# A change to a kernel

A Trainium2 kernel in raw Bass. Each change is traced through the code before it is run; then its result is given, and at the end why.

## The inputs

From the reference program:

~~~python
D_MODEL = 1024
BATCH = 1
SEQ = 512
DEPTH = 2
CHUNK = 64
N_MIXERS = 4
GROUP_W = D_MODEL // N_MIXERS
RET_HEADS = 4
RET_DIM = GROUP_W // RET_HEADS
SWA_Q_HEADS = 4
SWA_KV_HEADS = 2
SWA_DIM = GROUP_W // SWA_Q_HEADS
SWA_WINDOW = 128
SWA_PREV_CHUNKS = SWA_WINDOW // CHUNK - 1
MLA_HEADS = 4
MLA_NOPE = GROUP_W // MLA_HEADS
MLA_ROPE = MLA_NOPE // 2
MLA_V = GROUP_W // MLA_HEADS
MLA_Q_RANK = 3 * GROUP_W // 4
MLA_KV_RANK = GROUP_W // 2
QBLOCK = 128
S5_GROUP_CH = 16
S5_GROUPS = GROUP_W // S5_GROUP_CH
S5_STATE = 64
XA_HEADS = 4
XA_DIM = D_MODEL // XA_HEADS
MEM_TOKENS = 256
PEER_HEADS = 8
PEER_NKEYS = 128
PEER_EXPERTS = PEER_NKEYS * PEER_NKEYS
PEER_TOPK = 16
PEER_HALF = 128
PEER_BLOCK = 128
ROPE_THETA = 10000.0
EPS = 1e-6
NEG = -1e30
RET_COLS = 4 * RET_HEADS * RET_DIM
SWA_COLS = SWA_Q_HEADS * SWA_DIM + 2 * SWA_KV_HEADS * SWA_DIM
MLA_COLS = MLA_Q_RANK + MLA_KV_RANK + MLA_ROPE
S5_COLS = GROUP_W
N_IN = RET_COLS + SWA_COLS + MLA_COLS + S5_COLS
~~~

The reference program's inputs, by name, type and shape:

~~~text
x: float32 [1, 512, 1024]
mem: float32 [1, 256, 1024]
positions: int32 [1, 512]
g_mix: float32 [2, 1024]
w_in: float32 [2, 1024, 2144]
swa_sinks: float32 [2, 4]
swa_gq: float32 [2, 64]
swa_gk: float32 [2, 64]
mla_g_cq: float32 [2, 192]
mla_g_ckv: float32 [2, 128]
mla_w_uq: float32 [2, 192, 384]
mla_w_ukv: float32 [2, 128, 512]
mla_gq: float32 [2, 96]
mla_gk: float32 [2, 96]
s5_a_re: float32 [2, 16, 64]
s5_a_im: float32 [2, 16, 64]
s5_log_dt: float32 [2, 16]
s5_b_re: float32 [2, 16, 64, 16]
s5_b_im: float32 [2, 16, 64, 16]
s5_c_re: float32 [2, 16, 16, 64]
s5_c_im: float32 [2, 16, 16, 64]
s5_d: float32 [2, 256]
s5_w_glu: float32 [2, 256, 512]
g_out: float32 [2, 1024]
w_out: float32 [2, 1024, 1024]
g_xa: float32 [2, 1024]
g_mem: float32 [2, 1024]
xa_wq: float32 [2, 1024, 1024]
xa_wk: float32 [2, 1024, 1024]
xa_wv: float32 [2, 1024, 1024]
xa_wo: float32 [2, 1024, 1024]
xa_gq: float32 [2, 256]
xa_gk: float32 [2, 256]
g_ffn: float32 [2, 1024]
peer_wq: float32 [2, 1024, 2048]
peer_keys: float32 [2, 8, 2, 128, 128]
peer_u: float32 [2, 16384, 1024]
peer_v: float32 [2, 16384, 1024]
~~~

## The kernel

This version passes the check below. Parts that the changes do not touch are left out, as marked.

~~~python
import math
import numpy as np
import concourse.bass as bass
from concourse import mybir
from contextlib import ExitStack
F32 = mybir.dt.float32
I32 = mybir.dt.int32
U32 = mybir.dt.uint32
F32R = mybir.dt.float32r
ALU = mybir.AluOpType
ACT = mybir.ActivationFunctionType
AX = mybir.AxisListType
P = 128
DM = 1024
SEQ = 512
# ... lines 16 to 18 left out
KT = DM // P
TT = SEQ // P
HD = 64
NH = 4
MEM = 256
MT = MEM // P
Q_RANK, KV_RANK, ROPE = 192, 128, 32
MD = HD + ROPE
XD = 256
PH, TOPK, NKEY = 8, 16, 128
EPS = 1e-6
# ... lines 30 to 34 left out
C_CQ, C_CKV, C_KR = 1536, 1728, 1856
# ... lines 36 to 42 left out
        at = 0
# ... lines 44 to 51 left out
        self.t1, self.t2 = (take(TT, 8, HD // 2).rearrange("p (t h d) -> p t h d", t=TT, h=8) for n in range(2))
class Tally:
    def __init__(self):
        self.n = 0
    def one(self):
        self.n += 1
        return 1
def bcast(ap, axis, n):
    v = ap.unsqueeze(axis)
    shape = list(v.shape)
    shape[axis] = n
    return v.to_broadcast(shape)
# ... lines 64 to 99 left out
def rotate(e, done, tl, o1, o2, x1, x2, c, s, t1, t2):
    e.tensor_tensor(t1, x1, c, ALU.mult).then_inc(done, tl.one())
    e.tensor_tensor(t2, x2, s, ALU.mult).then_inc(done, tl.one())
    e.wait_ge(done, tl.n)
    e.tensor_tensor(o1, t1, t2, ALU.subtract).then_inc(done, tl.one())
    e.wait_ge(done, tl.n)
    e.tensor_tensor(t1, x1, s, ALU.mult).then_inc(done, tl.one())
    e.tensor_tensor(t2, x2, c, ALU.mult).then_inc(done, tl.one())
    e.wait_ge(done, tl.n)
    e.tensor_tensor(o2, t1, t2, ALU.add).then_inc(done, tl.one())
    e.wait_ge(done, tl.n)
def norm_scalar(e, tiles, junk, ss, ms, squares_ready, to_root, rooted, loads=()):
    for t in range(len(tiles) + 1):
# ... lines 113 to 119 left out
        if t:
            e.wait_ge(to_root, t)
            e.activation(ms[:, t - 1:t], ms[:, t - 1:t], ACT.Sqrt).then_inc(rooted, 1)
def norm_vector(e, done, tl, tiles, gains, xn, ss, ms, rs, squares_ready, to_root, rooted, rows_ready, loads=()):
    for t in range(len(tiles) + 1):
        if t < len(tiles):
            e.wait_ge(squares_ready, t + 1)
            e.tensor_scalar(ms[:, t:t + 1], ss[:, t:t + 1], 1.0 / DM, EPS, ALU.mult, ALU.add).then_inc(to_root, 1)
# ... lines 128 to 156 left out
class Stream:
    RAW, SPLIT = 4, 4
    def __init__(self, k, name, ctx, sems, blocks):
# ... lines 160 to 163 left out
        self.rounded, self.split, self.used = sems[0:3]
        self.loaded = sems[3:3 + self.RAW]
# ... lines 166 to 175 left out
    def round_block(self, e, b, pe_jobs, lo=0, hi=KT):
# ... lines 177 to 186 left out
    def low_block(self, e, b, lo=0, hi=KT):
# ... lines 188 to 192 left out
    def multiply(self, e, b, high, low, columns, owners, freed, pe_jobs, ready=None):
# ... lines 194 to 254 left out
def attend_vector(e, k, units, base, owners, done, tl, pe_jobs, vector_freed, s_ring, m, negm, sums, rsum, esink,
                  s_ready, p_ready, sink_ready):
    for s in range(len(units) + O_LAG):
        if s < len(units):
# ... lines 259 to 264 left out
            if u.mask is None:
                e.tensor_scalar(dst, src, u.scale, None, ALU.mult).then_inc(vector_freed, 1)
            else:
                e.scalar_tensor_tensor(out=dst, in0=src, scalar=u.scale, in1=u.mask, op0=ALU.mult, op1=ALU.add).then_inc(vector_freed, 1)
            e.wait_ge(vector_freed, owners[:n + 1].count("V"))
            e.tensor_reduce(m[:, s:s + 1], dst, AX.X, ALU.max).then_inc(done, tl.one())
# ... lines 271 to 276 left out
        if 0 <= w < len(units):
            u, at = units[w], slice(w, w + 1)
            e.wait_ge(p_ready, w + 1)
            if u.sink is not None:
                e.wait_ge(sink_ready, sum(v.sink is not None for v in units[:w + 1]))
# ... lines 282 to 285 left out
        if w >= 0:
# ... lines 287 to 289 left out
            e.tensor_scalar(u.out, k.bank[n % 8][:, 0:u.width], rsum[:, w:w + 1], None, ALU.mult).then_inc(vector_freed, 1)
def attend_scalar(e, k, units, base, pe_jobs, scalar_freed, s_ring, p_ring, pt_ring, negm, sums, esink,
                  s_ready, p_ready, sink_ready):
    for s in range(len(units) + T_LAG):
        if s < len(units):
# ... lines 295 to 297 left out
            if u.sink is not None:
                e.activation(esink[:, s:s + 1], u.sink, ACT.Exp, bias=negm[:, s:s + 1]).then_inc(sink_ready, 1)
# ... lines 300 to 311 left out
def projection(k, z, y, uT, s5, pre):
    nc, i = k.nc, k.i
    squares_ready, to_root, rooted, rows_ready, pe_jobs, vector_freed, scalar_freed, g_loaded, \
        par_loaded, vec, dt_ready, exp_ready, adt_ready, angle_ready, sine_ready, unit_ready, highs = k.sems[:17]
    cb_loaded = k.sems[25]
# ... lines 317 to 319 left out
    with ExitStack() as c:
# ... lines 321 to 324 left out
        stream = Stream(k, "m_w", c, k.sems[18:25], [(w_in, col, n, 8 + 4 * b, 4 if b < 4 else 2) for b, (col, n) in enumerate(blocks)])
        are, aim, dt, adt, th, red, cred, den, nr, t1, t2 = (k.sb("s5_" + n, [P, 8], ctx=c, filled=False) for n in
# ... lines 327 to 331 left out
        with nc.Block() as block:
# ... lines 333 to 343 left out
            def _(e):
                norm_scalar(e, [k.x_sb[:, t, :] for t in range(TT)], q1[:, 0:4, :].rearrange("p a b -> p (a b)"),
                            ss, ms, squares_ready, to_root, rooted)
# ... lines 347 to 366 left out
            def _(e):
                tl = Tally()
                done = vec
                e.wait_ge(g_loaded, 16)
                norm_vector(e, done, tl, [k.x_sb[:, t, :] for t in range(TT)], [g] * TT, xn, ss, ms, rs,
                            squares_ready, to_root, rooted, rows_ready)
                for n in range(8):
                    low_part(e, n, k, quarter(hh, n % 4, n // 4), quarter(hl, n % 4, n // 4), highs, n + 1, vector_freed)
# ... lines 375 to 378 left out
                reduce_angle(e, done, tl, th[:, :], ti[:, :], t1[:, :], red[:, :])
                half_pi_minus_abs(e, done, tl, red[:, :], cred[:, :])
                e.sem_inc(angle_ready)
                e.tensor_tensor(den[:, :], are[:, :], are[:, :], ALU.mult).then_inc(done, tl.one())
                e.tensor_tensor(t1[:, :], aim[:, :], aim[:, :], ALU.mult).then_inc(done, tl.one())
                e.wait_ge(done, tl.n)
                e.tensor_tensor(den[:, :], den[:, :], t1[:, :], ALU.add).then_inc(done, tl.one())
# ... lines 386 to 394 left out
                e.tensor_tensor(t1[:, :], nr[:, :], are[:, :], ALU.mult).then_inc(done, tl.one())
                e.tensor_tensor(t2[:, :], th[:, :], aim[:, :], ALU.mult).then_inc(done, tl.one())
                e.wait_ge(done, tl.n)
                e.tensor_tensor(t1[:, :], t1[:, :], t2[:, :], ALU.add).then_inc(done, tl.one())
                e.wait_ge(done, tl.n)
                e.tensor_tensor(s5.zr[:, :], t1[:, :], den[:, :], ALU.mult).then_inc(done, tl.one())
                e.wait_ge(done, tl.n)
                e.tensor_tensor(t1[:, :], th[:, :], are[:, :], ALU.mult).then_inc(done, tl.one())
                e.tensor_tensor(t2[:, :], nr[:, :], aim[:, :], ALU.mult).then_inc(done, tl.one())
                e.wait_ge(done, tl.n)
                e.tensor_tensor(t1[:, :], t1[:, :], t2[:, :], ALU.subtract).then_inc(done, tl.one())
                e.wait_ge(done, tl.n)
                e.tensor_tensor(s5.zi[:, :], t1[:, :], den[:, :], ALU.mult).then_inc(done, tl.one())
# ... lines 408 to 416 left out
                while n < SEQ:
                    pr, pi = (bcast(pw[:, at + x, :], 2, n) for x in range(2))
# ... lines 419 to 444 left out
                e.tensor_tensor(c1, cr, bcast(s5.zr[:, :], 2, P), ALU.mult).then_inc(done, tl.one())
                e.tensor_tensor(c2, ci, bcast(s5.zi[:, :], 2, P), ALU.mult).then_inc(done, tl.one())
# ... lines 447 to 450 left out
                e.tensor_tensor(c1, cr, bcast(nzi[:, :], 2, P), ALU.mult).then_inc(done, tl.one())
                e.tensor_tensor(c2, ci, bcast(nzr[:, :], 2, P), ALU.mult).then_inc(done, tl.one())
# ... lines 453 to 461 left out
            def _(e):
# ... lines 463 to 467 left out
                halves = {0: (vector_freed, 4), 4: (vector_freed, 8)}
# ... lines 469 to 471 left out
def s5_scan(k, z, uT, y, s5, pre):
    nc = k.nc
    o_loaded, pe_jobs, vec, w_done, bu_read, d_ready, gelu_ready, sig_ready, y_done, g_done, \
        lat_squared, lat_to_root, lat_rooted, lat_inverted, lat_made = k.sems[:15]
    with ExitStack() as c:
# ... lines 477 to 485 left out
        with nc.Block() as block:
# ... lines 487 to 514 left out
            def _(e):
                tl = Tally()
                done = vec
                for j in range(8):
# ... lines 519 to 539 left out
                    if j == 1:
                        e.wait_ge(lat_squared, 2 * TT)
                        for at, n in ((0, Q_RANK), (TT, KV_RANK)):
                            e.tensor_scalar(lst[:, at:at + TT], lst[:, at:at + TT], 1.0 / n, EPS, ALU.mult, ALU.add).then_inc(lat_to_root, 1)
# ... lines 544 to 546 left out
                x = z[:, :, 0:512].rearrange("p t (h two d) -> p t h two d", h=8, two=2)
                o_ = pre.rot.rearrange("p t h (two d) -> p t h two d", two=2)
                x1, x2 = x[:, :, :, 0, :], x[:, :, :, 1, :]
                cc, ss = bcast(k.cos[:, :, :], 2, 8), bcast(k.sin[:, :, :], 2, 8)
                e.wait_ge(o_loaded, 32)
                for q in range(2):
                    u, v, dst, op = ((cc, ss, o_[:, :, :, 0, :], ALU.subtract), (ss, cc, o_[:, :, :, 1, :], ALU.add))[q]
                    if q:
                        e.wait_ge(done, tl.n)
                    e.tensor_tensor(pre.t1, x1, u, ALU.mult).then_inc(done, tl.one())
                    e.tensor_tensor(pre.t2, x2, v, ALU.mult).then_inc(done, tl.one())
                    if q == 0:
                        e.wait_ge(done, tl.n)
                        e.tensor_tensor(dst, pre.t1, pre.t2, op).then_inc(done, tl.one())
# ... lines 561 to 563 left out
                    if q:
                        e.wait_ge(done, tl.n)
                        e.tensor_tensor(dst, pre.t1, pre.t2, op).then_inc(done, tl.one())
# ... lines 567 to 580 left out
            def _(e):
                for t in range(TT):
                    e.activation(sig[:, t, 0:Q_RANK], z[:, t, C_CQ:C_CKV], ACT.Square, accum_out=lst[:, t:t + 1]).then_inc(lat_squared, 1)
                    e.activation(yg[:, t // 2, t % 2 * KV_RANK:(t % 2 + 1) * KV_RANK], z[:, t, C_CKV:C_KR], ACT.Square,
# ... lines 585 to 588 left out
                for t in range(TT):
                    e.activation(pre.lat[:, t, 0:Q_RANK], z[:, t, C_CQ:C_CKV], ACT.Copy, scale=lrs[:, t:t + 1]).then_inc(lat_made, 1)
                    e.activation(pre.lat[:, t, Q_RANK:], z[:, t, C_CKV:C_KR], ACT.Copy, scale=lrs[:, TT + t:TT + t + 1]).then_inc(lat_made, 1)
                for q in range(2):
                    e.wait_ge(d_ready, q + 1)
                    e.activation(yg[:, q, :], a1[:, :] if q else a2[:, :], ACT.Gelu_apprx_tanh).then_inc(gelu_ready, 1)
                for t in range(TT):
                    e.wait_ge(pe_jobs, 16 + t + 1)
                    e.activation(sig[:, t, :], k.bank[t][:, GW:2 * GW], ACT.Sigmoid).then_inc(sig_ready, 1)
        k.section_ends()
def mixers(k, z, y, pre):
# ... lines 600 to 606 stand in the diff
    widths = [SEQ - P * j for j in range(TT)]
    starts = [sum(widths[:j]) for j in range(TT)]
    NW, HALF = 6, ROPE // 2
    with ExitStack() as c:
        def sb(name, shape, dt=F32):
            return k.sb("a_" + name, shape, dt, ctx=c, filled=False)
        gw, gq, gk = sb("gw", [P, NW * HD]), sb("gq", [P, MD]), sb("gk", [P, MD])
        gcq, gckv, sinks = sb("gcq", [P, 2]), sb("gckv", [P, 1]), sb("sinks", [P, NH])
        mask_w, mask_m, mask_r = sb("mask_w", [P, 2 * P]), sb("mask_m", [P, P]), sb("mask_r", [P, NH, SEQ])
        ident_r, mask_wr, mask_mr = sb("ident_r", [P, P], F32R), sb("mask_wr", [P, 2 * P], F32R), sb("mask_mr", [P, P], F32R)
        wuq, wukv = sb("wuq", [P, 2, NH * MD]), sb("wukv", [P, 512])
        lat, rot, t1, t2 = pre.lat, pre.rot, pre.t1, pre.t2
        turned = sb("turned", [P, 2 * NH, SEQ])
        rT = mT = turned
        shared = sb("shared", [P, NH * sum(widths)])
        sm = shared[:, :].rearrange("p (h w) -> p h w", h=NH)
# ... lines 623 to 626 left out
        qk = sb("qk", [P, TT, NW, HD])
        qr = sb("qr", [P, TT, NW, HD])
        st = sb("st", [P, TT, NW])
        scale, nscale, nsinks = sb("scale", [P, 2, TT, NH]), sb("nscale", [P, 2, TT, NH]), sb("nsinks", [P, NH])
        latT = sb("latT", [P, 3, SEQ])
        mq, kf = sb("mq", [P, TT, NH, MD]), sb("kf", [P, TT, NH, MD])
        kv = sb("kv", [P, TT, 512])
# ... lines 634 to 640 stand in the diff
            for t in range(TT):
                lo = max(0, t - 1) if kind == 0 else 0
                nk = t + 1 - lo
                some = max(1, 512 // (nk * P)) if nk < 3 else 1
                for h in range(0, NH, some):
                    pieces.append((kind, t, lo, nk, list(range(h, min(h + some, NH)))))
        def column(kind, t, h):
            return 16 * kind + NH * t + h
        def scores_of(p, x):
            kind, t, lo, nk, heads = pieces[p]
            at = heads.index(x) * nk * P
            return k.bank[2 + p % RING][:, at:at + nk * P]
        def group_of(p):
            return TT * pieces[p][0] + pieces[p][1]
        def ends_group(p):
# ... lines 656 to 662 stand in the diff
                e.tensor_tensor(turns[:, n, :, :, :], u, v, ALU.mult).then_inc(done, tl.one())
            e.wait_ge(done, tl.n)
            e.tensor_tensor(x1, turns[:, 0, :, :, :], turns[:, 1, :, :, :], ALU.subtract).then_inc(done, tl.one())
            e.tensor_tensor(x2, turns[:, 2, :, :, :], turns[:, 3, :, :, :], ALU.add).then_inc(done, tl.one())
        with nc.Block() as block:
            @block.sync
            def _(e):
                for name, dst in (("swa_g", gw), ("mla_gq", gq), ("mla_gk", gk), ("mla_gcq", gcq), ("mla_gckv", gckv),
                                  ("swa_sinks", sinks)):
                    e.dma_start(dst[:, :], k.at(name)).then_inc(p_loaded, 16)
                wq = k.at("mla_w_uq")
                e.dma_start(wuq[:, 0, :], wq[0:P, :]).then_inc(w_loaded, 16)
                e.dma_start(wuq[0:HD, 1, :], wq[P:Q_RANK, :]).then_inc(w_loaded, 16)
                e.dma_start(wukv[:, :], k.at("mla_w_ukv")).then_inc(w_loaded, 16)
                e.dma_start(mask_r[:, :, :], k.i["c_ret"]).then_inc(m_loaded, 16)
                e.dma_start(mask_w[:, :], k.i["c_window"]).then_inc(m_loaded, 16)
# ... lines 679 to 719 stand in the diff
                settle()
                e.tensor_tensor(hst[:, 16:32].rearrange("p (t h) -> p t h", t=TT), hst[:, 16:32].rearrange("p (t h) -> p t h", t=TT),
# ... lines 722 to 733 stand in the diff
                rq = hrs[:, 0:16].rearrange("p (t h) -> p t h", t=TT)
                e.tensor_scalar(scale[:, 1, :, :], rq, MD ** -0.5, None, ALU.mult).then_inc(done, tl.one())
                e.tensor_scalar(nscale[:, 1, :, :], rq, -MD ** -0.5, None, ALU.mult).then_inc(done, tl.one())
# ... lines 737 to 753 stand in the diff
                e.tensor_reduce(mu[:, :], o[:, :, :], AX.X, ALU.add).then_inc(done, tl.one())
                settle()
                e.tensor_scalar(mu[:, :], mu[:, :], 1.0 / HD, None, ALU.mult).then_inc(done, tl.one())
                settle()
                e.tensor_tensor(cen[:, :, :], o[:, :, :], bcast(mu[:, :], 2, HD), ALU.subtract).then_inc(done, tl.one())
                settle()
                e.tensor_tensor(sq[:, :, :], cen[:, :, :], cen[:, :, :], ALU.mult).then_inc(done, tl.one())
                settle()
                e.tensor_reduce(var[:, :], sq[:, :, :], AX.X, ALU.add).then_inc(done, tl.one())
                settle()
                e.tensor_scalar(var[:, :], var[:, :], 1.0 / HD, EPS, ALU.mult, ALU.add).then_inc(to_root, 1)
                e.wait_ge(rooted, 3)
                e.reciprocal(rs[:, :], var[:, :]).then_inc(done, tl.one())
                settle()
                e.tensor_tensor(sq[:, :, :], cen[:, :, :], bcast(rs[:, :], 2, HD), ALU.mult).then_inc(done, tl.one())
                settle()
# ... lines 770 to 772 left out
                settle()
                for p in range(len(pieces) + O_LAG):
                    if p < len(pieces):
                        kind, t, lo, nk, heads = pieces[p]
# ... lines 777 to 779 left out
                        e.tensor_reduce(m[:, some], k.bank[2 + p % RING][:, 0:len(heads) * nk * P].rearrange("p (h n) -> p h n", h=len(heads)),
                                        AX.X, ALU.max).then_inc(done, tl.one())
                        settle()
                        if kind == 0:
                            e.tensor_tensor(negm[:, some], m[:, some], nscale[:, kind, t, per], ALU.mult).then_inc(done, tl.one())
                            settle()
                            e.tensor_tensor(negm[:, some], negm[:, some], nsinks[:, per], ALU.min).then_inc(limited, 1)
                            if ends_group(p):
                                whole = slice(column(kind, t, 0), column(kind, t, NH))
                                e.wait_ge(limited, p + 1)
                                e.tensor_tensor(esink[:, whole], sinks[:, :], negm[:, whole], ALU.add).then_inc(sink_ready, 1)
# ... lines 791 to 793 left out
                    if w >= 0 and ends_group(w):
                        kind, t, lo, nk, heads = pieces[w]
                        whole = slice(column(kind, t, 0), column(kind, t, NH))
                        e.wait_ge(raised, w + 1)
                        if kind == 0:
                            e.wait_ge(sink_raised, t + 1)
                            e.tensor_tensor(sums[:, whole], sums[:, whole], esink[:, whole], ALU.add).then_inc(done, tl.one())
                            settle()
                        e.reciprocal(rsum[:, whole], sums[:, whole]).then_inc(done, tl.one())
                        settle()
                        e.wait_ge(weighed, w + 1)
                        e.tensor_tensor(y[:, t, 1 + kind, :].rearrange("p (h d) -> p h d", h=NH),
                                        k.bank[group_of(w) % 2][:, 0:GW].rearrange("p (h d) -> p h d", h=NH),
                                        bcast(rsum[:, whole], 2, HD), ALU.mult).then_inc(divided, 1)
            @block.scalar
            def _(e):
                e.activation(qr[:, :, :, :].rearrange("p t h d -> p t (h d)"), wz, ACT.Square).then_inc(squares_made, 1)
# ... lines 811 to 813 left out
                e.wait_ge(to_root, 1)
                e.activation(st[:, :, :], st[:, :, :], ACT.Sqrt).then_inc(rooted, 1)
                e.wait_ge(m_loaded, 48)
# ... lines 817 to 820 left out
                for n in range(J_UP, J_RS):
                    e.wait_ge(pe_jobs, n + 1)
                    t = (n - J_UP) // 2
                    if (n - J_UP) % 2 == 0:
                        src = k.bank[n % 8][:, 0:NH * MD].rearrange("p (h d) -> p h d", h=NH)
                        e.activation(mq[:, t, :, :], src, ACT.Copy)
                        e.activation(kf[:, t, :, :], src, ACT.Square).then_inc(scalar_freed, 1)
                    else:
                        e.activation(kv[:, t, :], k.bank[n % 8][:, :], ACT.Copy)
                        src = k.bank[n % 8][:, :].rearrange("p (h two d) -> p h two d", two=2, h=NH)[:, :, 0, :]
                        e.activation(cen[:, NH * t:NH * (t + 1), :], src, ACT.Square).then_inc(scalar_freed, 1)
                e.wait_ge(to_root, 2)
                e.activation(hst[:, :], hst[:, :], ACT.Sqrt).then_inc(rooted, 1)
                for n in range(J_WIN, J_RV):
                    e.wait_ge(pe_jobs, n + 1)
                    e.activation(wT[0:HD, n - J_WIN, :], k.bank[n % 8][0:HD, :], ACT.Copy).then_inc(scalar_freed, 1)
# ... lines 837 to 844 left out
                e.wait_ge(to_root, 3)
                e.activation(var[:, :], var[:, :], ACT.Sqrt).then_inc(rooted, 1)
                for p in range(len(pieces) + T_LAG):
                    if p < len(pieces):
                        kind, t, lo, nk, heads = pieces[p]
# ... lines 850 to 857 left out
                        if kind == 0 and ends_group(p):
                            whole = slice(column(kind, t, 0), column(kind, t, NH))
                            e.wait_ge(sink_ready, t + 1)
                            e.activation(esink[:, whole], esink[:, whole], ACT.Exp).then_inc(sink_raised, 1)
                    w = p - T_LAG
                    if w >= 0:
                        kind, t, lo, nk, heads = pieces[w]
                        e.wait_ge(flipped, w + 1)
                        if w >= RING:
                            e.wait_ge(weighed, w - RING + 1)
# ... lines 868 to 870 left out
            def _(e):
                for n, (lo, hi) in enumerate(((0, P), (P, Q_RANK), (Q_RANK, Q_RANK + KV_RANK))):
                    transpose_job(e, k.bank[n], [lat[:, t, lo:hi] for t in range(TT)], k.ident[:, :], pe_jobs)
# ... lines 874 to 877 left out
                e.wait_ge(vector_freed, 3)
                for n in range(J_UP, J_RS):
                    t = (n - J_UP) // 2
                    bank_free(e, n, owners, freed)
                    at = slice(t * P, (t + 1) * P)
                    if (n - J_UP) % 2 == 0:
                        pairs = [(latT[:, 0, at], wuq[:, 0, :]), (latT[0:HD, 1, at], wuq[0:HD, 1, :])]
# ... lines 885 to 891 stand in the diff
                    e.wait_ge(scalar_freed, 5 + h)
                    matmul_job(e, k.bank[n % 8][:, 0:widths[j]],
                               [(rT[:, 4 + h, j * P:(j + 1) * P], rT[:, h, j * P:SEQ])], pe_jobs)
                e.wait_ge(win_ready, 1)
                for n in range(J_WIN, J_RV):
                    bank_free(e, n, owners, freed)
                    transpose_job(e, k.bank[n % 8], [qr[:, t, n - J_WIN, :] for t in range(TT)], k.ident[:, :], pe_jobs)
                for n in range(J_RV, J_FULL):
                    t = n - J_RV
                    bank_free(e, n, owners, freed)
                    e.wait_ge(vector_freed, 19)
                    for h in range(NH):
                        for j in range(t + 1):
                            at = starts[j] + (t - j) * P
                            mm = e.matmul(k.bank[n % 8][:, h * HD:(h + 1) * HD], sm[:, h, at:at + P],
                                          z[:, j, C_RV + h * HD:C_RV + (h + 1) * HD], start=(j == 0), stop=(j == t))
                    mm.then_inc(pe_jobs, 1)
                e.wait_ge(q_ready, 1)
                for n in range(J_FULL, base):
                    bank_free(e, n, owners, freed)
                    h = n - J_FULL
                    if h == NH:
                        e.wait_ge(keys_ready, 1)
                    src = mq if h < NH else kf
# ... lines 916 to 921 stand in the diff
                        if p >= RING:
                            e.wait_ge(raised, p - RING + 1)
                        at = slice(t * P, (t + 1) * P)
                        for h in heads:
                            dst = scores_of(p, h)
                            if kind == 0:
                                e.matmul(dst, wT[:, h, at], wT[:, NH + h // 2, lo * P:(t + 1) * P], start=True, stop=False)
# ... lines 929 to 934 left out
                    if 0 <= w < len(pieces):
                        kind, t, lo, nk, heads = pieces[w]
# ... lines 937 to 942 left out
                    if w >= 0:
                        kind, t, lo, nk, heads = pieces[w]
                        e.wait_ge(copied, w + 1)
                        if heads[0] == 0 and group_of(w) >= 2:
                            e.wait_ge(divided, group_of(w) - 1)
                        for n, h in enumerate(heads):
                            for j in range(nk):
                                if kind == 0:
                                    v = z[:, lo + j, C_SV + h // 2 * HD:C_SV + (h // 2 + 1) * HD]
# ... lines 952 to 956 left out
                        mm.then_inc(weighed, 1)
        k.section_ends()
def mix_cross(k, y, memory):
    nc = k.nc
    g_loaded, gains_loaded, mem_loaded, mem_high, mem_low, y_squared, y_to_root, y_rooted, y_rows, \
        x_squared, x_to_root, x_rooted, x_rows, pe_jobs, vector_freed, scalar_freed, vec, highs, \
        s_ready, p_ready, sink_ready, head_root, head_rooted, heads_ready = k.sems[:24]
# ... lines 964 to 966 left out
    freed = {"V": vector_freed, "A": scalar_freed}
# ... lines 968 to 972 left out
    with ExitStack() as c:
# ... lines 974 to 976 left out
        go, g, gq, gk, gm = sb("go", [P, DM]), sb("g", [P, DM]), sb("gq", [P, 2]), sb("gk", [P, 2]), sb("gm", [P, KT])
# ... lines 978 to 991 left out
        st, qr = sb("st", [P, 24]), sb("qr", [P, 24])
# ... lines 993 to 995 left out
        units = [Unit([(qT[:, 2 * h + a, t * P:(t + 1) * P], kT[:, h, a, :]) for a in range(2)], MT, qr[:, NH * t + h:NH * t + h + 1], None, None,
# ... lines 997 to 1004 left out
        stream = Stream(k, "x_w", c, k.sems[24:31],
# ... lines 1006 to 1009 left out
        with nc.Block() as block:
            @block.sync
            def _(e):
# ... lines 1013 to 1017 left out
                for name, dst in (("xa_gq", gq), ("xa_gk", gk)):
# ... lines 1019 to 1026 left out
            def _(e):
                def y_squares(lo, hi):
                    for n in range(lo, hi):
# ... lines 1030 to 1055 left out
                e.activation(st[:, 16:24], st[:, 16:24], ACT.Sqrt).then_inc(head_rooted, 1)
                stream.round_block(e, O1, pe_jobs)
                stream.round_block(e, V0, pe_jobs, 0, stream.SPLIT)
                for t in range(TT + 1):
                    if t < TT:
                        e.wait_ge(vector_freed, v_freed(MIX + 8 + t))
# ... lines 1062 to 1078 left out
                e.activation(st[:, 0:16], st[:, 0:16], ACT.Sqrt).then_inc(head_rooted, 1)
                stream.round_block(e, W0, pe_jobs, 0, stream.SPLIT)
                copies(v_tok, V_SECOND, range(MT), 1)
                attend_scalar(e, k, units, base, pe_jobs, scalar_freed, s_ring, p_ring, pt_ring, negm, sums, esink,
                              s_ready, p_ready, sink_ready)
# ... lines 1084 to 1088 left out
            def _(e):
                tl = Tally()
# ... lines 1091 to 1095 left out
                def lows(first, count):
                    for n in range(8):
                        low_part(e, first + n, k, quarter(hh, n % 4, n // 4), quarter(hl, n % 4, n // 4), highs, count + n + 1, vector_freed)
                def add_to_x(first, half):
                    for t in range(TT):
# ... lines 1101 to 1103 left out
                        e.tensor_tensor(xs, xs, k.bank[n % 8][:, :], ALU.add).then_inc(vector_freed, 1)
                def head_squares(tok, t, half, at):
# ... lines 1106 to 1109 left out
                    e.tensor_reduce(st[:, at + NH * t + 2 * half:at + NH * t + 2 * half + 2],
                                    xn[:, TT, 0:512].rearrange("p (h d) -> p h d", h=2), AX.X, ALU.add).then_inc(done, tl.one())
                def head_means(some):
                    e.wait_ge(done, tl.n)
                    e.tensor_scalar(st[:, some], st[:, some], 1.0 / XD, EPS, ALU.mult, ALU.add).then_inc(head_root, 1)
# ... lines 1115 to 1122 left out
                e.tensor_scalar(yms[:, :], yss[:, :], 1.0 / GW, EPS, ALU.mult, ALU.add).then_inc(y_to_root, 1)
# ... lines 1124 to 1139 left out
                e.reciprocal(qr[:, some], st[:, some]).then_inc(done, tl.one())
                e.wait_ge(done, tl.n)
                for t in range(MT):
                    v = k_tok[:, t, :].rearrange("p (h d) -> p h d", h=NH)
                    e.tensor_tensor(v, v, bcast(qr[:, NH * (TT + t):NH * (TT + t + 1)], 2, XD), ALU.mult).then_inc(heads_ready, 1)
                add_to_x(MIX, 0)
                e.wait_ge(gains_loaded, 32)
                for n in range(NH):
                    e.wait_ge(pe_jobs, K_HEADS + n + 1)
                    e.tensor_tensor(kT[:, n, :, :], k.bank[(K_HEADS + n) % 8][:, :].rearrange("p (a n) -> p a n", a=2),
                                    bcast(gk[:, :], 2, MEM), ALU.mult).then_inc(vector_freed, 1)
# ... lines 1151 to 1153 left out
                for half in range(2):
# ... lines 1155 to 1160 left out
                    for n in range(4):
                        e.wait_ge(pe_jobs, first + n + 1)
                        e.tensor_scalar(qT[:, 4 * half + n, :], k.bank[(first + n) % 8][:, :], gq[:, n % 2:n % 2 + 1], None, ALU.mult)\
                         .then_inc(vector_freed, 1)
                e.wait_ge(head_rooted, 2)
                e.reciprocal(qr[:, 0:NH * TT], st[:, 0:NH * TT]).then_inc(done, tl.one())
                e.wait_ge(done, tl.n)
                e.tensor_scalar(qr[:, 0:NH * TT], qr[:, 0:NH * TT], XD ** -0.5, None, ALU.mult).then_inc(done, tl.one())
                e.wait_ge(done, tl.n)
                attend_vector(e, k, units, base, owners, done, tl, pe_jobs, vector_freed, s_ring, m, negm, sums, rsum,
                              esink, s_ready, p_ready, sink_ready)
# ... lines 1172 to 1175 left out
            def _(e):
# ... lines 1177 to 1216 left out
                for n in range(8):
# ... lines 1218 to 1221 left out
                    e.wait_ge(vector_freed, v_freed(last))
# ... lines 1223 to 1227 left out
def peer_scores(k, hh_, hl_, scores, ring):
    nc = k.nc
    g_loaded, k_loaded, squares_ready, to_root, rooted, rows_ready, pe_jobs, vector_freed, scalar_freed, vec, \
        highs, s_stored = k.sems[:12]
    u_rounded, u_low, u_loaded = k.sems[19], k.sems[20], k.sems[21:23]
# ... lines 1233 to 1236 left out
    with ExitStack() as c:
# ... lines 1238 to 1243 left out
        stream = Stream(k, "p_w", c, k.sems[12:19], [(wq, b * 512, 512, 8 + 4 * b, 4) for b in range(4)])
# ... lines 1245 to 1314 left out
def peer_experts(k, hh_, hl_, scores, gates, acts, ring):
# ... lines 1316 to 1319 left out
    HALF = P // 2
# ... lines 1321 to 1328 left out
    s_loaded, vec, exped, sel_ready, ramp_ready, oh_ready, turned, g_done, staged, step, u_round, u_split, \
        a_done, gelu_done = k.sems[:14]
    low_ready, second_ready, held, high_staged = k.sems[22:26]
    u_loaded, stored, a_stored = k.sems[14:16], k.sems[16:18], k.sems[18:18 + A_SLOTS]
    stored_first = k.sems[26:28]
    chunk_done, bank_done, v_round, v_split, gated, act_round, act_split = k.sems[28:35]
    v_loaded, act_loaded, g_loaded = k.sems[35:39], k.sems[39:43], k.sems[43:47]
# ... lines 1336 to 1338 left out
    with ExitStack() as c:
# ... lines 1340 to 1381 left out
        with nc.Block() as block:
# ... lines 1383 to 1433 left out
            def _(e):
# ... lines 1435 to 1498 left out
                e.sem_inc(gelu_done, 2)
                e.sem_inc(staged, 4)
                for slot in range(A_SLOTS):
                    e.sem_inc(a_stored[slot], 16)
                for half in range(2):
                    e.sem_inc(stored[half], 16 * (PIECES - 1))
                    e.sem_inc(stored_first[half], 16)
# ... lines 1506 to 1523 left out
            def _(e):
                def tile(t, last, lead):
                    for n in range(2, CHUNKS + (0 if last else 2)):
# ... lines 1527 to 1529 left out
                        for q in range(JOBS):
                            if q * STEPS // KT == n - lead:
                                e.wait_ge(second_ready, t * JOBS + q + 1)
                                e.tensor_tensor(oh_second[:, q % 2, :, 1, :], second[:, q % 2, :, :].bitcast(F32),
                                                bcast(gate_lo[:, SET * q:SET * (q + 1)], 2, NKEY), ALU.mult).then_inc(low_ready, 1)
# ... lines 1535 to 1545 left out
            def _(e):
                N_STEPS = 171
                def tile(t):
                    tl = Tally()
                    def settle():
                        e.wait_ge(step, t * N_STEPS + tl.n)
# ... lines 1552 to 1731 left out
def trunk(nc, i, out, scratch, debug=None):
    outer = ExitStack()
    with outer:
        k = Shared(nc, i)
        def sb(name, shape, dt=F32, ctx=outer, filled=True):
            v = ctx.enter_context(nc.sbuf_tensor(name, shape, dt))
            rest = -(-math.prod(shape[1:]) // 8) * 32 % ALIGN
            if filled and rest:
                ctx.enter_context(nc.sbuf_tensor(name + "_pad", [P, (ALIGN - rest) // 4], F32))
            return v
        k.sb = sb
        k.bank = [outer.enter_context(nc.psum_tensor(f"bank{n}", [P, 512], F32)) for n in range(8)]
        k.sems = [outer.enter_context(nc.semaphore(f"s{n}")) for n in range(48)]
# ... lines 1745 to 1748 left out
        k.cos = sb("cos", [P, TT, HD // 2])
        k.sin = sb("sin", [P, TT, HD // 2])
        with ExitStack() as c:
# ... lines 1752 to 1759 left out
            loaded, vec, angles, sines, x_loaded, mem_loaded, squares_ready, to_root, rooted, rows_ready, pe_jobs, copied, stored = k.sems[0:13]
# ... lines 1761 to 1860 left out
    same = (i // CHUNK) == (j // CHUNK)
    seen = (j // CHUNK) <= (i // CHUNK)
# ... lines 1863 to 1874 left out
def lay_out(a):
# ... lines 1876 to 1883 left out
    for part, (bp, cp) in enumerate(((a["s5_b_re"], a["s5_c_re"]), (a["s5_b_im"], a["s5_c_im"]))):
        for g in range(16):
            ch, st, j = slice(g % 8 * 16, g % 8 * 16 + 16), slice(g % 2 * 64, g % 2 * 64 + 64), g // 2
# ... lines 1887 to 1915 left out
~~~

## The check

Each version is built for the chip and then run in the instruction-level simulator with its race detector on. The run must end, and the outputs must be finite and agree with the reference within bounds. A version can fail by a data race, a semaphore race, a deadlock, NaN or inf, wrong values, a read of memory that it has not written, or a refusal by the build. The simulator fills memory that was never written with NaN and refuses most reads of bytes that still belong to an earlier tile. The race detector takes semaphore waits and drains, with what follows from them, as order. Queue order serves between TensorE's matmuls and transposes, except in the row-tile case below; on another engine it does not order a compute instruction's write after an earlier compute instruction's read, whatever the distance. It also counts as data races, when nothing orders them, two engines on one PSUM bank and 32-partition quadrant, reads included; two matmuls from different row tiles of one tiling mode into one bank and quadrant; and two Pool instructions in which different Q7 cores both read or both write the same 16 partitions, the cores being counted from each operand's start partition. A wait on an engine's compute instruction covers its earlier compute instructions. Most reads of SBUF or PSUM bytes last written under another tensor's name are refused, padding included.

## Change 1, to the kernel above

~~~diff
--- before.py
+++ after.py
@@ -600,7 +600,8 @@
     nc = k.nc
     p_loaded, w_loaded, m_loaded, pe_jobs, vec, vector_freed, scalar_freed, to_root, rooted, squares_made, \
         win_ready, q_ready, keys_ready, silu_ready, zeroed, masks_rounded, scored, limited, raised, flipped, copied, \
-        weighed, divided, sink_ready, sink_raised = k.sems[:25]
+        weighed, divided, sink_ready, sink_raised, \
+        pool, win_turned, win_squared = k.sems[:28]
     J_LAT, J_RT, J_UP, J_RS, J_WIN, J_RV, J_FULL, base = 0, 3, 11, 19, 35, 41, 45, 53
     owners = ["V"] * 3 + ["A"] * 16 + ["V"] * 16 + ["A"] * 18
     freed = {"V": vector_freed, "A": scalar_freed}
@@ -634,7 +635,7 @@
         wT = sb("wT", [P, NW, SEQ])
         hst, hrs, kst = sb("hst", [P, 32]), sb("hrs", [P, 32]), sb("kst", [P, TT])
         kr = sb("kr", [P, TT, ROPE])
-        turns = t1[:, :, :, :].rearrange("p n h d -> p n (h d)").rearrange("p n (t h d) -> p n t h d", t=TT, h=NH)
+        q_turns, k_turns = (f[:, :, :, :].rearrange("p n h d -> p n (h d)").rearrange("p n (t h d) -> p n t h d", t=TT, h=NH) for f in (t1, t2))
         m, negm, sums, rsum, esink = (sb(n, [P, 32]) for n in ("m", "negm", "sums", "rsum", "esink"))
         pieces = []
         for kind in range(2):
@@ -656,7 +657,7 @@
             return pieces[p][4][-1] == NH - 1
         wz = z[:, :, C_SQ:C_SV]
         kn = kv[:, :, :].rearrange("p t (h two d) -> p t h two d", two=2, h=NH)[:, :, :, 0, :]
-        def turn_heads(e, done, tl, x):
+        def turn_heads(e, done, tl, x, turns):
             x1, x2 = x[:, :, :, HD:HD + HALF], x[:, :, :, HD + HALF:MD]
             cc, ss = (bcast(f[:, :, :].rearrange("p t (d two) -> p t d two", two=2)[:, :, :, 0], 2, NH) for f in (k.cos, k.sin))
             for n, (u, v) in enumerate(((x1, cc), (x2, ss), (x1, ss), (x2, cc))):
@@ -679,41 +680,63 @@
                 e.dma_start(mask_m[:, :], k.i["c_causal"][:, SEQ - P:SEQ]).then_inc(m_loaded, 16)
             @block.gpsimd
             def _(e):
+                tl = Tally()
                 e.memset(turned[HD:P, :, :], 0.0).then_inc(zeroed, 1)
+                e.wait_ge(zeroed, 1)
+                e.wait_ge(p_loaded, 16 * 6)
+                e.tensor_tensor(qk[:, :, :, :].rearrange("p t h d -> p t (h d)"), wz, bcast(gw[:, :], 1, TT), ALU.mult).then_inc(pool, tl.one())
+                e.wait_ge(pool, tl.n)
+                e.wait_ge(win_squared, 1)
+                x = qk[:, :, :, :].rearrange("p t h (two d) -> p t h two d", two=2)
+                o_ = qr[:, :, :, :].rearrange("p t h (two d) -> p t h two d", two=2)
+                rotate(e, pool, tl, o_[:, :, :, 0, :], o_[:, :, :, 1, :], x[:, :, :, 0, :], x[:, :, :, 1, :],
+                       bcast(k.cos[:, :, :], 2, NW), bcast(k.sin[:, :, :], 2, NW), t1[:, :, 0:NW, :], t2[:, :, 0:NW, :])
+                e.sem_inc(win_turned)
                 e.memset(wT[HD:P, :, :], 0.0).then_inc(zeroed, 1)
+                e.wait_ge(zeroed, 2)
+                e.wait_ge(scalar_freed, 16)
+                every = mq[:, :, :, :].rearrange("p t h d -> p (t h) d")
+                e.tensor_tensor(every, every, bcast(gq[:, :], 1, TT * NH), ALU.mult).then_inc(pool, tl.one())
+                e.wait_ge(pool, tl.n)
+                turn_heads(e, pool, tl, mq, q_turns)
+                e.wait_ge(pool, tl.n)
+                e.sem_inc(q_ready)
             @block.vector
             def _(e):
                 tl = Tally()
                 done = vec
                 def settle():
                     e.wait_ge(done, tl.n)
+                def masked(lo, hi):
+                    for n in range(lo, hi):
+                        h, j = (n - J_RS) // TT, (n - J_RS) % TT
+                        e.wait_ge(pe_jobs, n + 1)
+                        e.tensor_tensor(sm[:, h, starts[j]:starts[j] + widths[j]], k.bank[n % 8][:, 0:widths[j]],
+                                        mask_r[:, h, 0:widths[j]], ALU.mult).then_inc(vector_freed, 1)
                 e.wait_ge(p_loaded, 16 * 6)
                 for n, (r, col) in enumerate(((P, 0), (HD, 1), (P, 0))):
                     e.wait_ge(pe_jobs, n + 1)
                     gain = (gcq if n < 2 else gckv)[0:r, col:col + 1]
                     e.tensor_scalar(latT[0:r, n, :], k.bank[n][0:r, :], gain, None, ALU.mult).then_inc(vector_freed, 1)
-                e.tensor_tensor(qk[:, :, :, :].rearrange("p t h d -> p t (h d)"), wz, bcast(gw[:, :], 1, TT), ALU.mult).then_inc(done, tl.one())
                 e.wait_ge(squares_made, 1)
                 e.tensor_reduce(st[:, :, :].rearrange("p t h -> p (t h)"), qr[:, :, :, :].rearrange("p t h d -> p (t h) d"), AX.X,
-                                ALU.add).then_inc(done, tl.one())
+                                ALU.add).then_inc(win_squared, 1)
+                e.wait_ge(win_squared, 1)
+                e.tensor_scalar(st[:, :, :], st[:, :, :], 1.0 / HD, EPS, ALU.mult, ALU.add).then_inc(to_root, 1)
+                e.tensor_tensor(kr[:, :, :], z[:, :, C_KR:], z[:, :, C_KR:], ALU.mult).then_inc(done, tl.one())
                 settle()
-                e.tensor_scalar(st[:, :, :], st[:, :, :], 1.0 / HD, EPS, ALU.mult, ALU.add).then_inc(to_root, 1)
+                e.tensor_reduce(kst[:, :], kr[:, :, :], AX.X, ALU.add).then_inc(done, tl.one())
                 e.wait_ge(rooted, 1)
                 e.reciprocal(st[:, :, :], st[:, :, :]).then_inc(done, tl.one())
                 settle()
-                e.tensor_tensor(qk[:, :, NH:NW, :], qk[:, :, NH:NW, :], bcast(st[:, :, NH:NW], 3, HD), ALU.mult).then_inc(done, tl.one())
                 e.tensor_scalar(scale[:, 0, :, :], st[:, :, 0:NH], HD ** -0.5, None, ALU.mult).then_inc(done, tl.one())
                 e.tensor_scalar(nscale[:, 0, :, :], st[:, :, 0:NH], -HD ** -0.5, None, ALU.mult).then_inc(done, tl.one())
                 e.tensor_scalar(nsinks[:, :], sinks[:, :], -1.0, None, ALU.mult).then_inc(done, tl.one())
-                settle()
-                x = qk[:, :, :, :].rearrange("p t h (two d) -> p t h two d", two=2)
-                o_ = qr[:, :, :, :].rearrange("p t h (two d) -> p t h two d", two=2)
-                rotate(e, done, tl, o_[:, :, :, 0, :], o_[:, :, :, 1, :], x[:, :, :, 0, :], x[:, :, :, 1, :],
-                       bcast(k.cos[:, :, :], 2, NW), bcast(k.sin[:, :, :], 2, NW), t1[:, :, 0:NW, :], t2[:, :, 0:NW, :])
-                e.sem_inc(win_ready)
-                e.tensor_tensor(kr[:, :, :], z[:, :, C_KR:], z[:, :, C_KR:], ALU.mult).then_inc(done, tl.one())
-                settle()
-                e.tensor_reduce(kst[:, :], kr[:, :, :], AX.X, ALU.add).then_inc(done, tl.one())
+                e.wait_ge(m_loaded, 48)
+                masked(J_RS, J_RS + 8)
+                e.wait_ge(win_turned, 1)
+                e.tensor_tensor(qr[:, :, NH:NW, :], qr[:, :, NH:NW, :], bcast(st[:, :, NH:NW], 3, HD), ALU.mult).then_inc(win_ready, 1)
+                masked(J_RS + 8, J_WIN)
                 e.wait_ge(scalar_freed, 16)
                 e.tensor_reduce(hst[:, 0:16], kf[:, :, :, :].rearrange("p t h d -> p (t h) d"), AX.X, ALU.add).then_inc(done, tl.one())
                 e.tensor_reduce(hst[:, 16:32], cen[:, :, :], AX.X, ALU.add).then_inc(done, tl.one())
@@ -722,12 +745,6 @@
                                 bcast(kst[:, :], 2, NH), ALU.add).then_inc(done, tl.one())
                 settle()
                 e.tensor_scalar(hst[:, :], hst[:, :], 1.0 / MD, EPS, ALU.mult, ALU.add).then_inc(to_root, 1)
-                every = mq[:, :, :, :].rearrange("p t h d -> p (t h) d")
-                e.tensor_tensor(every, every, bcast(gq[:, :], 1, TT * NH), ALU.mult).then_inc(done, tl.one())
-                settle()
-                turn_heads(e, done, tl, mq)
-                settle()
-                e.sem_inc(q_ready)
                 e.wait_ge(rooted, 2)
                 e.reciprocal(hrs[:, :], hst[:, :]).then_inc(done, tl.one())
                 settle()
@@ -737,17 +754,11 @@
                 rk = hrs[:, 16:32].rearrange("p (t h) -> p t h", t=TT)
                 e.tensor_tensor(kf[:, :, :, 0:HD], kn, bcast(rk, 3, HD), ALU.mult).then_inc(done, tl.one())
                 e.tensor_tensor(kf[:, :, :, HD:MD], bcast(z[:, :, C_KR:], 2, NH), bcast(rk, 3, ROPE), ALU.mult).then_inc(done, tl.one())
-                e.wait_ge(m_loaded, 48)
-                for n in range(J_RS, J_RS + 16):
-                    h, j = (n - J_RS) // TT, (n - J_RS) % TT
-                    e.wait_ge(pe_jobs, n + 1)
-                    e.tensor_tensor(sm[:, h, starts[j]:starts[j] + widths[j]], k.bank[n % 8][:, 0:widths[j]],
-                                    mask_r[:, h, 0:widths[j]], ALU.mult).then_inc(vector_freed, 1)
                 settle()
                 every = kf[:, :, :, :].rearrange("p t h d -> p (t h) d")
                 e.tensor_tensor(every, every, bcast(gk[:, :], 1, TT * NH), ALU.mult).then_inc(done, tl.one())
                 settle()
-                turn_heads(e, done, tl, kf)
+                turn_heads(e, done, tl, kf, k_turns)
                 settle()
                 e.sem_inc(keys_ready)
                 e.wait_ge(scalar_freed, 16 + 6 + 4)
@@ -885,7 +896,7 @@
                         matmul_job(e, k.bank[n % 8][:, 0:NH * MD], pairs, pe_jobs)
                     else:
                         matmul_job(e, k.bank[n % 8][:, :], [(latT[:, 2, at], wukv[:, :])], pe_jobs)
-                e.wait_ge(zeroed, 2)
+                e.wait_ge(zeroed, 1)
                 for n in range(J_RS, J_WIN):
                     h, j = (n - J_RS) // TT, (n - J_RS) % TT
                     bank_free(e, n, owners, freed)
@@ -916,6 +927,7 @@
                     transpose_job(e, k.bank[n % 8], [src[:, t, h % NH, :] for t in range(TT)], k.ident[:, :], pe_jobs)
                 e.wait_ge(scalar_freed, owners.count("A"))
                 e.wait_ge(masks_rounded, 3)
+                e.wait_ge(zeroed, 2)
                 for p in range(len(pieces) + O_LAG):
                     if p < len(pieces):
                         kind, t, lo, nk, heads = pieces[p]
~~~

### Trace

1. Hunks in order.
 - Semaphores: three names, `pool`, `win_turned`, `win_squared`, and the slice becomes `k.sems[:28]`.
 - Scratch: `turns` (on `t1`) becomes `q_turns` on `t1` and `k_turns` on `t2`.
 - `turn_heads` takes `turns` as an argument.
 - Pool: takes the window gain (`qk`), the rotation into `qr`, and the `mq` gain and turn; `zeroed` gets waits.
 - Vector: loses those blocks, scales `qr` key heads after the rotation, and runs the mask products (`sm`) earlier, in two halves of 8.
 - Vector: the old mask loop and `mq` block go.
 - PE: `zeroed` wait of 2 becomes 1 before J_RS; a wait of 2 is added before the score loop.

2. Semaphore count. The old list has 25 names ending in `sink_raised`, and three more make 28, matching the slice. The indices are 25, 26 and 27 of 48. `k.sems[25]` is also `cb_loaded` in `projection` and lies inside `k.sems[24:31]` in `mix_cross`, so this index is already shared by sections. The body of `section_ends` is left out; nothing printed sets these three apart from the reused others.

3. Scratch shapes. `t1` and `t2` are each [P, 4, 8, 32]. Merging h and d gives [P, 4, 256], and 256 = 4 * 4 * 16 for (t h d), so `turns[:, n]` is [P, 4, 4, 16], the shape of `x1` with HALF = 16. Both views are legal and no space is added.

4. Pool operand legality. The new Pool operands are `qk`, `wz` (a slice of `z`), `gw`, `qr`, `k.cos`, `k.sin`, `t1`, `t2`, `mq`, `gq`. All are SBUF, which respects the Trainium skill's PSUM page, where GpSimd has no PSUM access. Each has at most a partition and three free dims. They are plain fp32 multiplies, adds and subtracts.

5. Pool cores across start partitions. `e.memset(turned[HD:P, :, :], 0.0)` starts at partition 64, so core 0 counts from 64, while the following `qk` product starts at 0 and has core 4 on 64..79. Do these two overlap? `e.wait_ge(zeroed, 1)` stands between them. The second memset, on `wT[HD:P]`, comes after `rotate`, whose last line is `e.wait_ge(done, tl.n)`; after it stands `e.wait_ge(zeroed, 2)` before the `mq` product. Both borders are closed by waits. The Trainium skill's GPSIMD page asks for a wait between consecutive Pool instructions where the later one reads partitions that a different core wrote.

6. Pool chain counts. `qk` product: `pool` = 1, waited. `rotate`: two products to 3, wait; subtract 4, wait; two products 6, wait; add 7, wait. `t1` and `t2` are rewritten only after the subtract is waited. `mq` gain: 8, waited. `turn_heads`: four products to 12, wait, `x1` 13 and `x2` 14, then `e.wait_ge(pool, tl.n)` at 14 and `e.sem_inc(q_ready)`. The products of `turn_heads` read `x1` and `x2` before they are overwritten, with the wait at 12 between. No write meets an unfinished read.

7. `qr` handover. Scalar writes squares into `qr` with `squares_made`; Vector waits and reduces it with `win_squared`. Could Pool overwrite `qr` while it is being reduced? Pool waits `win_squared` 1 before `rotate`, so both the Scalar write and the Vector read are behind it. Vector then waits `win_turned` 1 before scaling `qr[:, :, NH:NW, :]`. PE waits `win_ready` 1, now attached to that scaling instruction itself, so its completion covers the scaled keys; the query heads are covered through `win_turned`.

8. Value of the moved scaling. Formerly keys were multiplied by `st` before rotation. Rotation is linear and `st` is one value per (partition, t, head), so scaling afterwards gives the same number up to rounding. Queries still get `scale[:, 0]`. `bcast(st[:, :, NH:NW], 3, HD)` is [P, 4, 2, 64], equal to the slice of `qr`.

9. Vector statistics. `win_squared` is waited before `tensor_scalar` on `st`, which carries `to_root` 1. Scalar takes the root; Vector waits `rooted` 1, takes the reciprocal and settles. Between them `kr` is squared, settled, and reduced into `kst`; that reduce has its increment counted, so the settle after the reciprocal covers it before `kst` is added to `hst`. The three instructions after that settle (`scale`, `nscale`, `nsinks`) increment `done` and are covered by a later settle. `scale`, `nscale` and the scaling of the `qr` key heads read `st` only after the reciprocal.

10. `mq` on Pool. Scalar's `mq` copy has no increment, but the following `kf` Square carries `scalar_freed`. There are 8 J_RT jobs and 8 J_UP jobs, so 16 means all four `mq` slices are written; a wait on an engine's compute instruction covers its earlier compute instructions. PE reads `mq` behind `q_ready`. Vector no longer touches `mq`.

11. `t2` shared by engines. Could Vector's `k_turns` meet Pool's use of `t2`? Pool's last use of `t2` is in `rotate`, before `win_turned`, which Vector waited long before `turn_heads(e, done, tl, kf, k_turns)`. Pool's later `q_turns` lies in `t1` only. The two may run at once on disjoint bytes.

12. `zeroed`. PE needs `turned` for J_RS and waits 1; the second increment can only come after Pool's own wait of 1, so count 1 always means the `turned` memset. `wT` rows 64..127 are first read in the score matmul `wT[:, h, at]`, behind the new `e.wait_ge(zeroed, 2)`. Scalar's `wT[0:HD]` copies are on other partitions. The later `mT` use of `turned` comes behind PE jobs that follow wait 1.

13. Deadlock trial. First trips: Vector's `masked(19, 27)` waits `pe_jobs` 20..27. PE job 19 uses bank 3, last held by job 11, owned by Scalar; jobs 19..26 need Scalar frees of 11..18. Scalar reaches those after `to_root` 1 and `m_loaded` 48, both satisfied without the mask products. Vector then waits `win_turned`; Pool needs only `p_loaded` and `win_squared`. Next, job 27 needs Vector's free of job 19, already given in the first half. Last, job 34 needs that of 26, also given. All J_RS jobs precede PE's `win_ready` wait, so `masked(27, 35)` completes. Job 35 needs the free of 27, and job 40 that of 32. Scalar's `to_root` 2 comes from `hst` after the second half, and J_WIN copies follow it. Vector's `vector_freed` still reaches 3 + 16 = 19 for J_RV. No cycle.

14. Early `sm` writes. `sm` is a view of `shared`, and it is now written before `hst` reads `kf` and `cen`. `kf` is its own tensor. Is `cen` or another live buffer a view of `shared`? Lines 623 to 626, where `cen` may be defined, are left out; if it were such a view, the squares would be lost before the `hst` reduction. Nothing printed shows that. `mask_r` is covered by `m_loaded` 48, three DMAs of 16.

15. `kf` after the removed loop. The two `kf` writes are followed by `settle()`, then the gain and the turn, each settled, then `keys_ready`. The removed `m_loaded` wait reappears earlier, so nothing is lost.

16. Weighing. All printed handovers close; the space and shapes do not grow. The riskiest new access is Pool's rotation over `qr`, closed by `e.wait_ge(win_squared, 1)`, with the Pool memset borders closed by the `zeroed` waits. The remaining doubt is the unseen use of `shared`. The forecast is that the version passes.

Verdict before the run: it passes the check (chance of passing: 84 in 100).

### Result

The version passed the check. It also gave the right result on a Trainium2 chip.

## Why change 1 passed

A near version failed with a data race:

~~~text
RaceCondition: Serialization hazard (Pool instruction with Q7 core 0 writing SBUF partitions 64-79 then Pool instruction with Q7 core 4 writing SBUF partitions 64-79): the earlier instruction is Pool instruction #80 and engine Pool is only synchronized with Pool instructions through #79 when the current instruction issues; two Q7 cores both reading, or both writing, the same 16 SBUF partitions at the same time can corrupt data and hang the Pool engine (seen on trn2 hardware). Make the Pool engine wait for the earlier instruction's completion before it issues the current one.
Earlier instruction:
[cut]
~~~

From that version to this one:

~~~diff
--- before.py
+++ after.py
@@ -683,4 +683,5 @@
                 tl = Tally()
                 e.memset(turned[HD:P, :, :], 0.0).then_inc(zeroed, 1)
+                e.wait_ge(zeroed, 1)
                 e.wait_ge(p_loaded, 16 * 6)
                 e.tensor_tensor(qk[:, :, :, :].rearrange("p t h d -> p t (h d)"), wz, bcast(gw[:, :], 1, TT), ALU.mult).then_inc(pool, tl.one())
@@ -693,4 +694,5 @@
                 e.sem_inc(win_turned)
                 e.memset(wT[HD:P, :, :], 0.0).then_inc(zeroed, 1)
+                e.wait_ge(zeroed, 2)
                 e.wait_ge(scalar_freed, 16)
                 every = mq[:, :, :, :].rearrange("p t h d -> p (t h) d")
~~~

The easiest place to break is the border between a Pool instruction that starts at partition 64 and one that starts at 0. In `e.memset(turned[HD:P, :, :], 0.0)` core 0 writes partitions 64-79; in the `qk` product, which starts at 0, core 4 writes them. `e.wait_ge(zeroed, 1)` stands between the two. `e.memset(wT[HD:P, :, :], 0.0)` meets the `mq` product in the same way, and `e.wait_ge(zeroed, 2)` stands there. `rotate` ends in its own wait, so the border before that second memset is also closed.

The near version lacks just these two waits. Its message names core 0, then core 4, both writing 64-79, with Pool synchronized only through #79 when #80 is the earlier instruction. It does not name the buffers; the `turned` memset and the `qk` product, issued first, are the likely pair. `e.wait_ge(p_loaded, 16 * 6)` and `e.wait_ge(scalar_freed, 16)` wait on other work and order neither pair.

The deciding rule comes from the message: the Pool engine must wait for the earlier instruction's completion. The Trainium skill's GPSIMD page adds that consecutive Pool instructions are no barrier between cores.

The trace in hindsight. The forecast was right. Step 5 decided it: it counted core 0 from partition 64 against core 4 and closed both borders with the `zeroed` waits, exactly what the near version lacks. The counts hold on recount: `pool` reaches 14, `scalar_freed` 16 covers jobs 3 to 18, and `vector_freed` reaches 19. Step 14 rested on left-out lines, where `cen` might be a view of `shared`; step 2 left open the unseen body of `section_ends`. The pass settles both for this version, since neither lost squares nor a semaphore race appeared.

To carry over. When work is moved to the Pool engine beside instructions whose operands start at another partition, count the Q7 cores from each operand's start and look for a wait on the earlier instruction's completion, or an explicit drain, wherever two different cores both read or both write the same 16 partitions.
